# MoE token gather: high/low split of the normalised activations moved ahead of the first expert quarter, with changed pools and engines for the two halves

A Trainium2 kernel in Tile, reviewed for correctness before it was run.

## The reference

~~~python
import math
import numpy as np
import jax
import jax.numpy as jnp
from jax import lax
D_MODEL = 1024
BATCH = 1
SEQ = 256
DEPTH = 2
SB_HEADS = 8
SB_HEAD_DIM = 64
SB_WIDTH = SB_HEADS * SB_HEAD_DIM
SSM_WIDTH = D_MODEL - SB_WIDTH
SSM_GROUP = 16
SSM_GROUPS = SSM_WIDTH // SSM_GROUP
SSM_STATE = 64
Q_BLOCK = 128
NSA_HEADS = 16
NSA_KV_HEADS = 4
NSA_HEAD_DIM = 64
CMP_LEN = 32
CMP_STRIDE = 16
CMP_HIDDEN = 256
SEL_LEN = 64
SEL_TOP = 8
WINDOW = 512
SEL_Q_CHUNK = 32
ROPE_THETA = 10000.0
FORCE_BONUS = 1e4
NEG = -1e30
N_EXPERTS = 16
N_GROUPS = 4
EXPERTS_PER_GROUP = N_EXPERTS // N_GROUPS
TOP_K = 2
D_EXPERT = 512
ALPHA = (2 * DEPTH) ** 0.25
BETA = (8 * DEPTH) ** -0.25
LN_EPS = 1e-5
kernel_name = 'hybrid_stickbreak_s5_nsa_grouped_moe_deepnorm'
def layer_norm(x, g, b):
    xf = x.astype(jnp.float32)
    mu = jnp.mean(xf, axis=-1, keepdims=True)
    var = jnp.mean(jnp.square(xf - mu), axis=-1, keepdims=True)
    return ((xf - mu) * lax.rsqrt(var + LN_EPS) * g + b).astype(x.dtype)
def rope_tables(pos, dim):
    inv = ROPE_THETA ** (-jnp.arange(0, dim, 2, dtype=jnp.float32) / dim)
    ang = pos.astype(jnp.float32)[:, None] * inv[None, :]
    return jnp.cos(ang), jnp.sin(ang)
def apply_rope(x, cos, sin):
    x1, x2 = jnp.split(x.astype(jnp.float32), 2, axis=-1)
    c = cos[None, :, None, :]
    s = sin[None, :, None, :]
    return jnp.concatenate([x1 * c - x2 * s, x1 * s + x2 * c], axis=-1).astype(x.dtype)
def stick_breaking_attention(q, k, v):
    B, L, H, d = q.shape
    scale = d ** -0.5
    outs = []
    for i in range(L // Q_BLOCK):
        q0 = i * Q_BLOCK
        kend = q0 + Q_BLOCK
        z = jnp.einsum('bqhd,bkhd->bhqk', q[:, q0:kend], k[:, :kend]).astype(jnp.float32) * scale
        t = q0 + jnp.arange(Q_BLOCK)
        s = jnp.arange(kend)
        mask = s[None, :] < t[:, None]
        log_1mb = jnp.where(mask, -jax.nn.softplus(z), 0.0)
        after = lax.cumsum(log_1mb, axis=3, reverse=True) - log_1mb
        w = jnp.where(mask, jnp.exp(jax.nn.log_sigmoid(z) + after), 0.0)
        outs.append(jnp.einsum('bhqk,bkhd->bqhd', w.astype(v.dtype), v[:, :kend]))
    return jnp.concatenate(outs, axis=1)
def _ssm_combine(e1, e2):
    a1r, a1i, b1r, b1i = e1
    a2r, a2i, b2r, b2i = e2
    return (a2r * a1r - a2i * a1i,
            a2r * a1i + a2i * a1r,
            a2r * b1r - a2i * b1i + b2r,
            a2r * b1i + a2i * b1r + b2i)
def s5_ssm(u, lam_re, lam_im, log_dt, b_re, b_im, c_re, c_im, d_skip):
    Bsz, L, W = u.shape
    uf = u.astype(jnp.float32).reshape(Bsz, L, SSM_GROUPS, SSM_GROUP)
    dt = jnp.exp(log_dt.astype(jnp.float32))[:, None]
    lr = lam_re.astype(jnp.float32)
    li = lam_im.astype(jnp.float32)
    mag = jnp.exp(lr * dt)
    a_re = mag * jnp.cos(li * dt)
    a_im = mag * jnp.sin(li * dt)
    den = lr * lr + li * li
    nr = a_re - 1.0
    f_re = (nr * lr + a_im * li) / den
    f_im = (a_im * lr - nr * li) / den
    br = b_re.astype(jnp.float32)
    bi = b_im.astype(jnp.float32)
    bb_re = f_re[..., None] * br - f_im[..., None] * bi
    bb_im = f_re[..., None] * bi + f_im[..., None] * br
    bu_re = jnp.einsum('blgh,gph->lbgp', uf, bb_re)
    bu_im = jnp.einsum('blgh,gph->lbgp', uf, bb_im)
    shp = (L, 1, SSM_GROUPS, SSM_STATE)
    elems = (jnp.broadcast_to(a_re[None, None], shp), jnp.broadcast_to(a_im[None, None], shp), bu_re, bu_im)
    _, _, xr, xi = lax.associative_scan(_ssm_combine, elems, axis=0)
    y = (jnp.einsum('ghp,lbgp->blgh', c_re.astype(jnp.float32), xr)
         - jnp.einsum('ghp,lbgp->blgh', c_im.astype(jnp.float32), xi))
    y = y.reshape(Bsz, L, W) + d_skip.astype(jnp.float32) * u.astype(jnp.float32)
    return y.astype(u.dtype)
def even_mixer(x, w_in, lam_re, lam_im, log_dt, b_re, b_im, c_re, c_im, d_skip, w_glu, w_out):
    B, L, _ = x.shape
    proj = x @ w_in
    q, k, v, u = jnp.split(proj, [SB_WIDTH, 2 * SB_WIDTH, 3 * SB_WIDTH], axis=-1)
    shp = (B, L, SB_HEADS, SB_HEAD_DIM)
    o_a = stick_breaking_attention(q.reshape(shp), k.reshape(shp), v.reshape(shp)).reshape(B, L, SB_WIDTH)
    y = s5_ssm(u, lam_re, lam_im, log_dt, b_re, b_im, c_re, c_im, d_skip)
    h = jax.nn.gelu(y)
    o_b = h * jax.nn.sigmoid(h @ w_glu)
    return jnp.concatenate([o_a, o_b], axis=-1) @ w_out
def compress_blocks(t, pos_emb, w1, w2, starts):
    B, L, G, d = t.shape
    idx = jnp.asarray((starts[:, None] + np.arange(CMP_LEN)[None, :]).astype(np.int32))
    blk = t[:, idx] + pos_emb[:, None, :]
    flat = jnp.moveaxis(blk, 3, 2).reshape(B, idx.shape[0], G, CMP_LEN * d)
    return jax.nn.gelu(flat @ w1) @ w2
def nsa_mixer(x, w_in, cmp_pos_k, cmp_w1_k, cmp_w2_k, cmp_pos_v, cmp_w1_v, cmp_w2_v, w_out):
    B, L, _ = x.shape
    H, G, d = NSA_HEADS, NSA_KV_HEADS, NSA_HEAD_DIM
    R = H // G
    scale = d ** -0.5
    kvw = G * d
    proj = x @ w_in
    cuts = [H * d + i * kvw for i in range(7)]
    q, kc, vc, ks, vs, kw, vw, gate = jnp.split(proj, cuts, axis=-1)
    pos = jnp.arange(L)
    cos, sin = rope_tables(pos, d)
    q = apply_rope(q.reshape(B, L, H, d), cos, sin).reshape(B, L, G, R, d)
    kc, vc, ks, vs, kw, vw = [a.reshape(B, L, G, d) for a in (kc, vc, ks, vs, kw, vw)]
    ks = apply_rope(ks, cos, sin)
    kw = apply_rope(kw, cos, sin)
    M = (L - CMP_LEN) // CMP_STRIDE + 1
    cmp_start = np.arange(M) * CMP_STRIDE
    cmp_end = cmp_start + CMP_LEN - 1
    k_cmp = compress_blocks(kc, cmp_pos_k, cmp_w1_k, cmp_w2_k, cmp_start)
    c_cos, c_sin = rope_tables(jnp.asarray(cmp_end.astype(np.int32)), d)
    k_cmp = apply_rope(k_cmp, c_cos, c_sin)
    v_cmp = compress_blocks(vc, cmp_pos_v, cmp_w1_v, cmp_w2_v, cmp_start)
    s_c = jnp.einsum('blgrd,bmgd->blgrm', q, k_cmp).astype(jnp.float32) * scale
    valid_c = (jnp.asarray(cmp_end.astype(np.int32))[None, :] <= pos[:, None])[None, :, None, None, :]
    p_c = jnp.where(valid_c, jax.nn.softmax(jnp.where(valid_c, s_c, NEG), axis=-1), 0.0)
    o_c = jnp.einsum('blgrm,bmgd->blgrd', p_c.astype(v_cmp.dtype), v_cmp)
    NB = L // SEL_LEN
    n_sel = min(SEL_TOP, NB)
    sel_start = np.arange(NB) * SEL_LEN
    ov = ((cmp_start[:, None] < sel_start[None, :] + SEL_LEN)
          & (cmp_start[:, None] + CMP_LEN > sel_start[None, :])).astype(np.float32)
    imp = jnp.einsum('blgrm,mn->blgn', p_c, jnp.asarray(ov))
    blk = jnp.arange(NB)
    cur = pos // SEL_LEN
    valid_s = blk[None, :] * SEL_LEN <= pos[:, None]
    forced = (blk[None, :] == 0) | (blk[None, :] == cur[:, None]) | (blk[None, :] == cur[:, None] - 1)
    score = jnp.where(valid_s[None, :, None, :],
                      imp + jnp.where(forced, FORCE_BONUS, 0.0)[None, :, None, :], NEG)
    _, sel_idx = lax.top_k(score, n_sel)
    ks_t = ks.reshape(B, NB, SEL_LEN, G, d).transpose(0, 3, 1, 2, 4)
    vs_t = vs.reshape(B, NB, SEL_LEN, G, d).transpose(0, 3, 1, 2, 4)
    b_ix = jnp.arange(B)[:, None, None, None]
    g_ix = jnp.arange(G)[None, None, :, None]
    def sel_chunk(c):
        q0 = c * SEL_Q_CHUNK
        qc = lax.dynamic_slice_in_dim(q, q0, SEL_Q_CHUNK, axis=1)
        ic = lax.dynamic_slice_in_dim(sel_idx, q0, SEL_Q_CHUNK, axis=1)
        kg = ks_t[b_ix, g_ix, ic]
        vg = vs_t[b_ix, g_ix, ic]
        s = jnp.einsum('bcgrd,bcgnsd->bcgrns', qc, kg).astype(jnp.float32) * scale
        kpos = ic[..., None] * SEL_LEN + jnp.arange(SEL_LEN)
        tq = q0 + jnp.arange(SEL_Q_CHUNK)
        mask = (kpos <= tq[None, :, None, None, None])[:, :, :, None]
        s = jnp.where(mask, s, NEG).reshape(B, SEL_Q_CHUNK, G, R, n_sel * SEL_LEN)
        p = jax.nn.softmax(s, axis=-1).reshape(B, SEL_Q_CHUNK, G, R, n_sel, SEL_LEN)
        return jnp.einsum('bcgrns,bcgnsd->bcgrd', p.astype(vg.dtype), vg)
    o_s = lax.map(sel_chunk, jnp.arange(L // SEL_Q_CHUNK))
    o_s = jnp.moveaxis(o_s, 0, 1).reshape(B, L, G, R, d)
    span = WINDOW + Q_BLOCK
    kw_pad = jnp.pad(kw, ((0, 0), (WINDOW, 0), (0, 0), (0, 0)))
    vw_pad = jnp.pad(vw, ((0, 0), (WINDOW, 0), (0, 0), (0, 0)))
    def win_block(i):
        q0 = i * Q_BLOCK
        qb = lax.dynamic_slice_in_dim(q, q0, Q_BLOCK, axis=1)
        kb = lax.dynamic_slice_in_dim(kw_pad, q0, span, axis=1)
        vb = lax.dynamic_slice_in_dim(vw_pad, q0, span, axis=1)
        s = jnp.einsum('bqgrd,bkgd->bqgrk', qb, kb).astype(jnp.float32) * scale
        kpos = q0 - WINDOW + jnp.arange(span)
        tq = q0 + jnp.arange(Q_BLOCK)
        mask = ((kpos[None, :] <= tq[:, None]) & (kpos[None, :] > tq[:, None] - WINDOW)
                & (kpos[None, :] >= 0))
        s = jnp.where(mask[None, :, None, None, :], s, NEG)
        p = jax.nn.softmax(s, axis=-1)
        return jnp.einsum('bqgrk,bkgd->bqgrd', p.astype(vb.dtype), vb)
    o_w = lax.map(win_block, jnp.arange(L // Q_BLOCK))
    o_w = jnp.moveaxis(o_w, 0, 1).reshape(B, L, G, R, d)
    g = jax.nn.sigmoid(gate.astype(jnp.float32)).reshape(B, L, G, R, 3).astype(x.dtype)
    o = g[..., 0:1] * o_c + g[..., 1:2] * o_s + g[..., 2:3] * o_w
    return o.reshape(B, L, H * d) @ w_out
def moe_ffn(x, w_router, b_router, w1, w3, w2):
    B, L, D = x.shape
    xt = x.reshape(B * L, D)
    n_tok = xt.shape[0]
    aff = jax.nn.sigmoid((xt @ w_router).astype(jnp.float32))
    sel = aff + b_router.astype(jnp.float32)
    grp = sel.reshape(n_tok, N_GROUPS, EXPERTS_PER_GROUP)
    grp_score = lax.top_k(grp, 2)[0].sum(-1)
    g_idx = jnp.argmax(grp_score, axis=-1)
    in_grp = jnp.take_along_axis(grp, g_idx[:, None, None], axis=1)[:, 0]
    _, loc = lax.top_k(in_grp, TOP_K)
    e_idx = g_idx[:, None] * EXPERTS_PER_GROUP + loc
    w_sel = jnp.take_along_axis(aff, e_idx, axis=1)
    w_sel = w_sel / jnp.sum(w_sel, axis=-1, keepdims=True)
    gates = jnp.sum(jax.nn.one_hot(e_idx, N_EXPERTS, dtype=jnp.float32) * w_sel[..., None], axis=1).astype(x.dtype)
    y = jnp.zeros_like(xt)
    for e in range(N_EXPERTS):
        h = jax.nn.silu(xt @ w1[e]) * (xt @ w3[e])
        y = y + gates[:, e:e + 1] * (h @ w2[e])
    return y.reshape(B, L, D)
def setup_inputs(seed: int = 0) -> dict:
    key = jax.random.key(seed)
    keys = iter(jax.random.split(key, 48))
    def nrm(shape, scale):
        return jax.random.normal(next(keys), shape, jnp.float32) * scale
    def gain():
        return 1.0 + nrm((D_MODEL,), 0.02)
    def bias():
        return nrm((D_MODEL,), 0.02)
    D = D_MODEL
    nsa_in = NSA_HEADS * NSA_HEAD_DIM + 6 * NSA_KV_HEADS * NSA_HEAD_DIM + 3 * NSA_HEADS
    inp = {}
    inp['x'] = nrm((BATCH, SEQ, D), 1.0)
    inp['w_in_0'] = nrm((D, 3 * SB_WIDTH + SSM_WIDTH), D ** -0.5)
    inp['ssm_lam_re'] = -0.5 + nrm((SSM_GROUPS, SSM_STATE), 0.01)
    inp['ssm_lam_im'] = math.pi * jnp.arange(SSM_STATE, dtype=jnp.float32)[None, :] + nrm((SSM_GROUPS, SSM_STATE), 0.01)
    inp['ssm_log_dt'] = jax.random.uniform(next(keys), (SSM_GROUPS,), jnp.float32, math.log(1e-3), math.log(1e-1))
    inp['ssm_b_re'] = nrm((SSM_GROUPS, SSM_STATE, SSM_GROUP), (2 * SSM_GROUP) ** -0.5)
    inp['ssm_b_im'] = nrm((SSM_GROUPS, SSM_STATE, SSM_GROUP), (2 * SSM_GROUP) ** -0.5)
    inp['ssm_c_re'] = nrm((SSM_GROUPS, SSM_GROUP, SSM_STATE), SSM_STATE ** -0.5)
    inp['ssm_c_im'] = nrm((SSM_GROUPS, SSM_GROUP, SSM_STATE), SSM_STATE ** -0.5)
    inp['ssm_d'] = 1.0 + nrm((SSM_WIDTH,), 0.1)
    inp['w_glu'] = nrm((SSM_WIDTH, SSM_WIDTH), SSM_WIDTH ** -0.5)
    inp['w_out_0'] = nrm((D, D), BETA * D ** -0.5)
    inp['ln_mix_g_0'] = gain()
    inp['ln_mix_b_0'] = bias()
    inp['ln_ffn_g_0'] = gain()
    inp['ln_ffn_b_0'] = bias()
    inp['w1_0'] = nrm((N_EXPERTS, D, D_EXPERT), D ** -0.5)
    inp['w3_0'] = nrm((N_EXPERTS, D, D_EXPERT), D ** -0.5)
    inp['w2_0'] = nrm((N_EXPERTS, D_EXPERT, D), BETA * D_EXPERT ** -0.5)
    inp['w_in_1'] = nrm((D, nsa_in), D ** -0.5)
    inp['cmp_pos_k'] = nrm((CMP_LEN, NSA_HEAD_DIM), 0.1)
    inp['cmp_w1_k'] = nrm((CMP_LEN * NSA_HEAD_DIM, CMP_HIDDEN), (CMP_LEN * NSA_HEAD_DIM) ** -0.5)
    inp['cmp_w2_k'] = nrm((CMP_HIDDEN, NSA_HEAD_DIM), CMP_HIDDEN ** -0.5)
    inp['cmp_pos_v'] = nrm((CMP_LEN, NSA_HEAD_DIM), 0.1)
    inp['cmp_w1_v'] = nrm((CMP_LEN * NSA_HEAD_DIM, CMP_HIDDEN), (CMP_LEN * NSA_HEAD_DIM) ** -0.5)
    inp['cmp_w2_v'] = nrm((CMP_HIDDEN, NSA_HEAD_DIM), CMP_HIDDEN ** -0.5)
    inp['w_out_1'] = nrm((NSA_HEADS * NSA_HEAD_DIM, D), BETA * (NSA_HEADS * NSA_HEAD_DIM) ** -0.5)
    inp['ln_mix_g_1'] = gain()
    inp['ln_mix_b_1'] = bias()
    inp['ln_ffn_g_1'] = gain()
    inp['ln_ffn_b_1'] = bias()
    inp['w1_1'] = nrm((N_EXPERTS, D, D_EXPERT), D ** -0.5)
    inp['w3_1'] = nrm((N_EXPERTS, D, D_EXPERT), D ** -0.5)
    inp['w2_1'] = nrm((N_EXPERTS, D_EXPERT, D), BETA * D_EXPERT ** -0.5)
    inp['w_router'] = nrm((D, N_EXPERTS), D ** -0.5)
    inp['b_router'] = nrm((N_EXPERTS,), 0.01)
    return inp
def reference(x, w_in_0, ssm_lam_re, ssm_lam_im, ssm_log_dt, ssm_b_re, ssm_b_im, ssm_c_re, ssm_c_im, ssm_d,
              w_glu, w_out_0, ln_mix_g_0, ln_mix_b_0, ln_ffn_g_0, ln_ffn_b_0, w1_0, w3_0, w2_0,
              w_in_1, cmp_pos_k, cmp_w1_k, cmp_w2_k, cmp_pos_v, cmp_w1_v, cmp_w2_v, w_out_1,
              ln_mix_g_1, ln_mix_b_1, ln_ffn_g_1, ln_ffn_b_1, w1_1, w3_1, w2_1,
              w_router, b_router):
    even_params = (w_in_0, ssm_lam_re, ssm_lam_im, ssm_log_dt, ssm_b_re, ssm_b_im, ssm_c_re, ssm_c_im,
                   ssm_d, w_glu, w_out_0)
    odd_params = (w_in_1, cmp_pos_k, cmp_w1_k, cmp_w2_k, cmp_pos_v, cmp_w1_v, cmp_w2_v, w_out_1)
    ln_params = ((ln_mix_g_0, ln_mix_b_0, ln_ffn_g_0, ln_ffn_b_0),
                 (ln_mix_g_1, ln_mix_b_1, ln_ffn_g_1, ln_ffn_b_1))
    experts = ((w1_0, w3_0, w2_0), (w1_1, w3_1, w2_1))
    h = x
    for layer in range(DEPTH):
        if layer % 2 == 0:
            m = even_mixer(h, *even_params)
        else:
            m = nsa_mixer(h, *odd_params)
        g_m, b_m, g_f, b_f = ln_params[layer]
        h = layer_norm(ALPHA * h + m, g_m, b_m)
        h = layer_norm(ALPHA * h + moe_ffn(h, w_router, b_router, *experts[layer]), g_f, b_f)
    return h
_drawn_inputs = setup_inputs
def setup_inputs(seed=0):
    import zlib
    import numpy as np
    out = dict(_drawn_inputs(seed))
    spreads = {}
    factors = {'ssm_lam_re': 64.0,
     'ssm_log_dt': 24.296,
     'ssm_b_im': 23.016,
     'ssm_c_im': 28.408,
     'cmp_pos_k': 8.0,
     'ln_ffn_g_1': 8.629,
     'ln_ffn_b_1': 8.136,
     'ssm_lam_im': 8.0,
     'ssm_b_re': 8.0,
     'ssm_c_re': 8.0,
     'cmp_pos_v': 3.529}
    for name, (base, spread) in spreads.items():
        noise = np.random.default_rng([zlib.crc32(name.encode()), seed]).standard_normal(out[name].shape)
        drawn = base * np.exp(spread * noise) if base else spread * noise
        out[name] = jnp.asarray(drawn.astype(out[name].dtype))
    for name, factor in factors.items():
        out[name] = (out[name] * factor).astype(out[name].dtype)
    return out
~~~

## The kernel before

This version passed the check below.

Parts that the change does not touch are left out, as marked.

~~~python
import math
import numpy as np
import concourse.bacc as bacc
import concourse.bass as bass
import concourse.tile as tile
from concourse import mybir
from concourse.bass_utils import run_bass_kernel_spmd
F32 = mybir.dt.float32
F32R = mybir.dt.float32r
BF = mybir.dt.bfloat16
I32 = mybir.dt.int32
U32 = mybir.dt.uint32
AF = mybir.ActivationFunctionType
ALU = mybir.AluOpType
AX = mybir.AxisListType
P = 128
D = 1024
KC = D // P
T = 256
NE = 16
DE = 512
SL = 64
LIMIT = SL
ALPHA = (2 * 2) ** 0.25
EPS = 1e-5
BIG = 1e30
MAGIC = 12582912.0
RS = (1.50209848, 1.66719475, 1.24933281)
NOSYNC = mybir.DependencyInfo(mybir.DependencyClass.NoSync, mybir.DependencyReason.DATA)
NU = 20
NS = 3
N2 = 9
WARM = 3
ORD = {mybir.EngineType.PE}
WARM0 = 5
WARM2 = 2
LAG = 2
PSC = (lambda h: False, lambda h: True)
OV = 3
LATE = (8, 10)
LATE_S = 11
FIRST = 2
IN_S = 20
CT = (3, 10)
CAP = (5, 9, 19, 20, 10, 14, 12, 10)
class K:
    def __init__(self, ctx, tc, a):
        self.tc, self.nc, self.a = tc, tc.nc, a
        self.const = ctx.enter_context(tc.tile_pool(name="const", bufs=1))
        self.wk = ctx.enter_context(tc.tile_pool(name="wk", bufs=1))
        self.psp = ctx.enter_context(tc.tile_pool(name="ps", bufs=1, space=bass.MemoryType.PSUM))
        self.drp = ctx.enter_context(tc.tile_pool(name="dr", bufs=1, space=bass.MemoryType.DRAM))
        self.R = self.ident = self.lmv = None
        self.mx = self.const.tile([1, 2], F32, name="mx")
        self.mxi = self.const.tile([1, 1], I32, name="mxi")
# ... lines 56 to 71 left out
    def sb(self, shape, dt=F32, tag=None, bufs=1):
        return self.wk.tile(shape, dt, tag=tag, bufs=bufs, name=self.uid(tag))
# ... lines 74 to 79 left out
    def mm(self, shape=(P, 512), dt=F32):
        return self.psp.tile(list(shape), dt, tag="mm", bufs=4, name=self.uid("mm"))
    def acc(self, shape=(P, 512), dt=F32):
        return self.psp.tile(list(shape), dt, tag="acc", bufs=4, name=self.uid("acc"))
    def table(self, name):
        return self.tc.keep_in_program_order(self.nc.scalar.preload_act_table_set(name))
    def follow(self, ins, first):
        self.tc.add_manual_dep(ins.ins, first.ins.name, NOSYNC, reason="order")
# ... lines 88 to 147 left out
    def split(self, x, shape=None):
        n = x.shape[-1]
        s = self.s([P, 2, n], F32R)
        a = self.nc.scalar.activation(s[:, 0], x, AF.Copy)
        if self.behind is not None:
            self.follow(a, self.behind)
        self.mark = self.nc.vector.tensor_tensor(s[:, 1], x, s[:, 0].bitcast(F32), ALU.subtract)
        if self.cut is not None:
            self.follow(self.mark, self.cut)
# ... lines 157 to 175 left out
    def pack(self, name, dt, parts, t=None):
        if t is None:
            t = self.const.tile([P, sum(math.prod(sh) for sh in parts)], dt, name="c_" + name)
# ... lines 179 to 182 left out
        o, r = 0, []
        for sh in parts:
            m = math.prod(sh)
            v = t[:, o:o + m]
# ... lines 187 to 214 left out
    def ln_scale(self, t):
# ... lines 216 to 224 left out
        def square():
            for j in range(t.stop - t.start):
                c = slice(j, j + 1)
                v.scalar_tensor_tensor(q[:, c], y[:, c], ve[:, c], y[:, c], ALU.mult, ALU.mult)
        square()
# ... lines 230 to 235 left out
    def ln_part(self, n, out, t, h, on_act):
        mv, _, y, _, nm = self.lmv
        c = slice(h * 512, h * 512 + 512)
        if on_act:
            self.nc.scalar.activation(n[:, t, c], out[h][t], AF.Identity, bias=nm[:, t:t + 1], scale=y[:, t:t + 1])
        else:
            self.behind = self.nc.vector.tensor_scalar(n[:, t, c], out[h][t], mv[:, t, 0:1], y[:, t:t + 1], ALU.subtract, ALU.mult)
    def busy(self, x, n):
        pt = self.mm()
# ... lines 245 to 248 left out
    def ln_close(self, out):
        self.busy(self.c512, WARM)
        n = self.n0
        if n is None:
            n = self.u([P, 2, D])
            self.ln_scale(slice(0, 2))
            for h in range(2):
                for t in range(2):
                    self.ln_part(n, out, t, h, t == 1)
        else:
            self.ln_scale(slice(1, 2))
            for h in range(2):
                self.ln_part(n, out, 1, h, h == 1)
        self.n0 = self.lmv = None
        return n
    def ln_first(self, out):
        self.n0 = n = self.u([P, 2, D])
        self.ln_scale(slice(0, 1))
        for h in range(2):
            self.ln_part(n, out, 0, h, True)
    def ln_transpose(self, li, n, store=None):
        nc = self.nc
        hT = self.u([P, KC, T])
        for k in range(KC):
            pt = self.acc() if k in (4, 5) else self.mm()
            for t in range(2):
                nc.tensor.transpose(pt[:, t * P:(t + 1) * P], n[:, t, k * P:(k + 1) * P], self.ident)
            self.scaled(hT[:, k], pt[:, 0:T], li, k, k % 2)
            if store is not None and k % 2:
                nc.sync.dma_start(store[:, k - 1:k + 1], hT[:, k - 1:k + 1])
        return hT
    def scaled(self, o, x, li, k, on_act):
        g, b = self.ln_cols[:, li, 0, k:k + 1], self.ln_cols[:, li, 1, k:k + 1]
        if on_act:
            self.last_act = self.nc.scalar.activation(o, x, AF.Identity, bias=b, scale=g)
# ... lines 284 to 344 left out
    def gates(self, layer):
        nc = self.nc
        self.routed = nc.vector.tensor_reduce(self.mx[:, layer:layer + 1], self.rk[0:1, 64:64 + NE], AX.X, ALU.max)
        self.follow(self.routed, self.hot)
        if layer == 1:
            nc.vector.tensor_tensor(self.mx[:, 0:1], self.mx[:, 0:1], self.mx[:, 1:2], ALU.max)
            nc.vector.tensor_copy(self.mxi, self.mx[:, 0:1])
        if self.R is None:
            self.R = self.const.tile([P, 2, P + 2 * NE], F32R, name="R")
            for t in range(2):
                nc.scalar.activation(self.R[:, t, 0:P], self.ident, AF.Copy)
        w = self.sb([P, 2, NE], tag="gw")
        self.follow(nc.vector.tensor_tensor(w, self.aff, self.mb, ALU.mult), self.hot)
        s = self.sb([P, 2], tag="gsum")
        nc.vector.tensor_reduce(s, w, AX.X, ALU.add)
        nc.vector.reciprocal(s, s)
        g = self.sb([P, 2, NE], tag="gate")
        nc.vector.tensor_tensor(g, w, s[:, :, None].broadcast_to([P, 2, NE]), ALU.mult)
        if self.full:
            ov = self.sb([P, 2, NE], tag="gov")
            nc.vector.scalar_tensor_tensor(ov, self.kk, float(SL), g, ALU.is_ge, ALU.mult)
            self.gov = ov
        gh, gl = self.R[:, :, P:P + NE], self.R[:, :, P + NE:]
        nc.vector.tensor_copy(gh, g)
        nc.vector.tensor_tensor(gl, g, gh.bitcast(F32), ALU.subtract)
    def one_hot(self, q):
        G = self.b2([P, 2, 4, SL], F32R)
        for t in range(2):
            self.hot = self.nc.vector.tensor_tensor(G[:, t], self.iota[:, None, 0:SL].broadcast_to([P, 4, SL]),
                                         self.kk[:, t, q * 4:q * 4 + 4, None].broadcast_to([P, 4, SL]), ALU.is_equal)
        return G
    def gather(self, li, G, ns, xe, ks):
        nc = self.nc
        m = len(ns)
        for k in ks:
            pg = self.mm()
            for i in range(2 * m):
                t, x = i // m, ns[i % m]
                g = G[:, t].rearrange("p e s -> p (e s)")
                nc.tensor.matmul(pg[:, 0:T], x[:, t, k * P:(k + 1) * P], g.bitcast(F32) if m == 1 else g,
                                 start=(i == 0), stop=(i == 2 * m - 1))
            self.scaled(xe[:, k].rearrange("p e s -> p (e s)"), pg[:, 0:T], li, k, k % 2)
    def moe(self, li, layer, n, hT):
        nc = self.nc
        logits = self.route(hT, layer)
        for _ in LATE:
            self.issue_late()
        ns = (n,)
        out = [[self.acc() for _ in range(2)] for _ in range(2)]
        for half in range(2):
            self.tail = self.residual(hT, out, half, True, logits)
        self.busy(self.c512[:, 0:T], WARM2)
        self.issue(CAP[2] + 1)
        G, xe = self.one_hot(0), self.s([P, KC, 4, SL])
        self.cap = CAP[3]
        def up(h, e, ks):
            for k in ks:
                w = self.halves()
                for c in range(2):
                    self.mark = nc.tensor.matmul(h[c * 64:(c + 1) * 64], xe[:, k, e + c], w[c],
                                                 start=(k == 0), stop=(k == KC - 1))
                if k % 2:
                    self.issue()
            return h
        def gate_t(G, p):
            e = (p % 2) * 2
            pst = self.mm()
            pt = pst[:, 0:2 * (P + 2 * NE)].rearrange("p (t n) -> p t n", t=2)
            for t in range(2):
                nc.tensor.matmul(pt[:, t], G[:, t, e:e + 2].rearrange("p e s -> p (e s)"), self.R[:, t], start=(t == 0),
                                 stop=(t == 1), skip_group_check=True)
            sT = self.b2((P, T), F32R)
            nc.vector.tensor_copy(sT.rearrange("p (t n) -> p t n", t=2), pt[:, :, 0:P])
            gs = self.sb([P, 1], tag="gslot", bufs=2)
            for c in range(2):
                s = slice(c * 64, c * 64 + 64)
                g4 = pt[s, :, P:].rearrange("p t (x e) -> p t x e", x=2)[:, :, :, 2 * p + c]
                nc.vector.tensor_reduce(gs[s], g4, AX.XY, ALU.add)
            return sT, gs
        def down(p, half, hx, sT, gs, amid=None):
            y = self.mm()
            for f in range(4):
                if f == 2 and amid is not None:
                    amid()
                w = self.half()
                for c in range(2):
                    self.mark = nc.tensor.matmul(y[c * 64:(c + 1) * 64], hx[:, f, c * 64:(c + 1) * 64], w[:, c * 512:c * 512 + 512],
                                                 start=(f == 0), stop=(f == 3))
                if f % 2:
                    self.issue()
            yh, yl = self.b2(dt=F32R), self.b2(dt=F32R)
            nc.scalar.activation(yh, y, AF.Copy, scale=gs)
            nc.vector.scalar_tensor_tensor(yl, y, gs, yh.bitcast(F32), ALU.mult, ALU.subtract)
            def add():
                for j, yy in enumerate((yh, yl)):
                    for t in range(2):
                        self.tail = nc.tensor.matmul(out[half][t], sT[:, t * P:(t + 1) * P], yy, start=False,
                                                     stop=(p == 7 and j == 1), skip_group_check=True)
                        self.follow(self.tail, self.mark)
                if p == 7:
                    self.ln_half(out, half)
            return add
        def parts(n):
            nh, nl = self.s([P, 2, D], F32R), self.u([P, 2, D], F32R)
            for t in range(2):
                nc.scalar.activation(nh[:, t], n[:, t], AF.Copy)
                nc.gpsimd.tensor_tensor(nl[:, t], n[:, t], nh[:, t].bitcast(F32), ALU.subtract)
            return nh, nl
        self.gather(li, G, ns, xe, range(FIRST))
        h1 = self.mm()
        for k in range(0, KC, 2):
            h1 = up(h1, 0, range(k, k + 2))
            if FIRST + k < KC:
                self.gather(li, G, ns, xe, range(FIRST + k, min(FIRST + k + 2, KC)))
        self.gates(layer)
        rest = []
        with self.tc.manual_schedule(engines=ORD):
            for p in range(NE // 2):
                e = (p % 2) * 2
                if p == 6 and layer == 0:
                    self.nsa_consts()
                if p > 5:
                    self.cap = CAP[p]
                if e == 0 and p < 6:
                    Gn = self.one_hot(p // 2 + 1)
                sg = self.b2((P, DE))
                nc.scalar.activation(sg, h1, AF.Silu)
                if p == 1:
                    ns = parts(n)
                h3 = up(self.mm(), e, range(2))
                while rest:
                    rest.pop(0)()
                h3 = up(h3, e, range(2, KC))
                sT, gs = gate_t(G, p)
                for f2 in range(2):
                    s = slice(f2 * 256, f2 * 256 + 256)
                    nc.vector.tensor_tensor(sg[:, s], sg[:, s], h3[:, s], ALU.mult)
                if p % 2 and p < 6:
                    self.gather(li, Gn, ns, xe, range(KC))
                    G = Gn
                if p == OV and self.full:
                    self.overflow(li, layer, ns, out)
                if p < 7:
                    h1 = up(self.mm(), (e + 2) % 4, range(4))
                ph = self.mm()
                hx = self.b2((P, 4, P))
                for f in range(4):
                    nc.tensor.transpose(ph[:, f * P:(f + 1) * P], sg[:, f * P:(f + 1) * P], self.ident)
                nc.vector.tensor_copy(hx.rearrange("p f s -> p (f s)"), ph)
                if p < 7:
                    h1 = up(h1, (e + 2) % 4, range(4, KC))
                else:
                    rest.append(down(6, 1, *last))
                add = down(p, 0, hx, sT, gs)
                while rest and p < 7:
                    rest.pop(0)()
                if p == 6:
                    last = hx, sT, gs
                    rest.append(add)
                elif p == 7:
                    rest.append(down(p, 1, hx, sT, gs, add))
                else:
                    rest.append(down(p, 1, hx, sT, gs))
                    add()
        for add in rest:
            add()
        return out
    def overflow(self, li, layer, ns, out):
        nc, tc = self.nc, self.tc
        w = self.a[f"moe_{layer}"].rearrange("(x y) p (k c f) -> x y p k c f", x=8, k=2, c=2)
        gt = self.sb([P, 2, 2], tag="ov_g")
        room = [self.b2() for _ in range(2)]
        for r in room:
            self.follow(nc.gpsimd.memset(r[:, 0:1], 0.0), self.routed)
        hh, pieces = ([r[:, j * P:j * P + P] for j in range(4)] for r in room)
        n, hT = pieces[:2]
        with tc.For_i(0, NE // 2, 1) as pair:
            nc.vector.tensor_copy(gt, self.gov[:, :, bass.ds(pair * 2, 2)])
            for c in range(2):
                for t in range(2):
                    for f in range(4):
                        ps, pt = [self.mm() for _ in range(2)], self.mm()
                        for k in range(KC):
                            s = slice(k * P, k * P + P)
                            nc.vector.tensor_tensor(n, ns[0][:, t, s].bitcast(F32), ns[1][:, t, s].bitcast(F32), ALU.add)
                            nc.tensor.transpose(pt[:, 0:P], n, self.ident)
                            self.scaled(hT, pt[:, 0:P], li, k, False)
                            for which in range(2):
                                src = w[bass.ds(pair, 1), which * 4 + k // 2, :, k % 2, c, f * P:(f + 1) * P]
                                nc.gpsimd.dma_start(pieces[2 + which], src.rearrange("o p f -> (o p) f"))
                                nc.tensor.matmul(ps[which][:, 0:P], pieces[2 + which], hT, start=(k == 0), stop=(k == KC - 1))
                        nc.scalar.activation(hh[f], ps[0][:, 0:P], AF.Silu)
                        nc.vector.tensor_tensor(hh[f], hh[f], ps[1][:, 0:P], ALU.mult)
                    for half in range(2):
                        for q in range(4):
                            pp, s = self.mm(), slice(q * P, q * P + P)
                            for f in range(4):
                                src = w[bass.ds(pair, 1), 8 + half * 2 + f // 2, :, f % 2, c, s]
                                nc.gpsimd.dma_start(pieces[f], src.rearrange("o p f -> (o p) f"))
                                nc.tensor.matmul(pp[:, 0:P], hh[f], pieces[f], start=(f == 0), stop=(f == 3))
                            nc.vector.tensor_scalar(n, pp[:, 0:P], gt[:, t, c:c + 1], None, ALU.mult)
                            nc.tensor.matmul(out[half][t][:, s], self.ident, n, start=False, stop=False, skip_group_check=True)
    def cmul(self, eng, o, x, y, t, sign=1):
        sub, add = (ALU.subtract, ALU.add) if sign == 1 else (ALU.add, ALU.subtract)
        eng.tensor_tensor(t[0], x[0], y[0], ALU.mult)
        eng.tensor_tensor(t[1], x[1], y[1], ALU.mult)
# ... lines 551 to 554 left out
    def s5_tables(self, load_x, room):
        nc = self.nc
        v, g = nc.vector, nc.gpsimd
        NP = 16
        us, ua, ub = self.u(), self.u(), self.u()
# ... lines 560 to 565 left out
        nc.sync.dma_start(bc, self.a["s5_bc"])
        lr, li, ldt = par[:, 0], par[:, 1], par[:, 2]
        cols = us[:, 0:960].rearrange("p (n a) -> p n a", a=NP)
        ints = us.bitcast(I32)[:, 1424:1456].rearrange("p (n a) -> p n a", a=NP)
# ... lines 570 to 584 left out
        def stt(a, sc, b, op0, op1, o=None):
            o = new() if o is None else o
            v.scalar_tensor_tensor(o, a, sc, b, op0, op1)
            return o
        add, mul, sub = ALU.add, ALU.mult, ALU.subtract
        def rnd(x, f):
            m = ts(x, f, MAGIC, mul, add)
# ... lines 592 to 612 left out
        tt(dt, e2, mul, o=dt)
        th = tt(li, dt, mul)
        x = tt(lr, dt, mul)
        em, e1, e2 = exp_parts(x)
        mag = stt(em, 1.0, e1, add, mul)
        tt(mag, e2, mul, o=mag)
        E = tt(e1, e2, mul)
# ... lines 620 to 642 left out
        den = tt(lr, lr, mul)
        tt(li, li, mul, o=t1)
        tt(den, t1, add, o=den)
        v.reciprocal(den, den)
        fre = tt(nr, lr, mul)
        tt(aim, li, mul, o=t1)
        tt(fre, t1, add, o=fre)
        tt(fre, den, mul, o=fre)
        fim = tt(aim, lr, mul)
        tt(nr, li, mul, o=t1)
        tt(fim, t1, sub, o=fim)
        tt(fim, den, mul, o=fim)
# ... lines 655 to 693 left out
    def s5_turns(self):
        nc, s5 = self.nc, self.s5
        v, g = nc.vector, nc.gpsimd
        rot, rb, trb, dec = s5["rot"], s5["rb"], s5["trb"], s5["dec"]
        w = lambda x: x[:, :, None].broadcast_to([P, 16, 32])
        A, B, M = trb[:, 0], trb[:, 1], rb[:, 0]
# ... lines 700 to 702 left out
        v.tensor_scalar(M, M, 0.5 / math.pi, MAGIC, ALU.mult, ALU.add)
        v.tensor_scalar(M, M, MAGIC, None, ALU.subtract)
        for c in (-6.28125, -1.93500518798828125e-3, -3.019915981956752864e-7):
            v.scalar_tensor_tensor(A, M, c, A, ALU.mult, ALU.add)
# ... lines 707 to 710 left out
        self.logs = self.table("natural_log_exp_and_others")
        self.follow(nc.scalar.activation(dec, w(s5["d8"]), AF.Copy), self.logs)
        g.memset(dec[:, :, 0:1], 0.0)
        nc.scalar.activation(B, B, AF.Square)
        v.tensor_scalar(rot[:, 0], B, -2.0, 1.0, ALU.mult, ALU.add)
        x, y, t = (rot[:, 0], rot[:, 1]), (w(s5["are"]), w(s5["aim"])), (trb[:, 0], trb[:, 1])
        for o, (a, b), op in ((rb[:, 0], (0, 1), ALU.subtract), (rb[:, 1], (1, 0), ALU.add)):
            v.tensor_tensor(t[0], x[a], y[0], ALU.mult)
            v.tensor_tensor(t[1], x[b], y[1], ALU.mult)
            v.tensor_tensor(o, t[0], t[1], op)
    def s5_powers(self, pw, x, xr, out, room):
        nc = self.nc
        sh = [P, 8, 8, 16]
        for ri in range(2):
            tmp = room.rearrange("p a n -> p (a n)").rearrange("p (q a d h) -> p q a d h", q=2, a=8, d=8)
            for q in range(2):
                s = slice(q * 8, q * 8 + 8)
                bx = lambda y: y[:, s, ri, None, :].broadcast_to(sh)
                bp = lambda j: pw[:, j, s, :, None].broadcast_to(sh)
# ... lines 730 to 733 left out
    def s5_kernel(self, ca, bd):
        nc, s5 = self.nc, self.s5
        nc.gpsimd.memset(bd, 0.0)
        for g in range(2):
            s = slice(g * 64, g * 64 + 64)
            nc.scalar.activation(bd[s, :, :, g * 16:g * 16 + 16], s5["bb"][s], AF.Copy)
        pk = self.mm()
        for k4 in range(4):
            for ri in range(2):
                for q in range(4):
                    pr = k4 * 4 + q
                    nc.tensor.matmul(pk[q * 32:q * 32 + 32, k4 * P:k4 * P + P], bd[:, pr, ri],
                                     ca[ri][:, pr].rearrange("p d h -> p (d h)"), start=(ri == 0), stop=(ri == 1),
                                     skip_group_check=True, tile_position=(0, q * 32))
        ks = self.b2([P, 4, P])
        nc.scalar.activation(ks.rearrange("p k n -> p (k n)"), pk, AF.Copy)
        nc.gpsimd.tensor_tensor(ks[:, :, 0:16], ks[:, :, 0:16], self.s5dd, ALU.add)
        kds = []
        for kh in range(2):
            kd = self.drp.tile([16, 16, P], F32, name=f"kd{kh}")
            nc.sync.dma_start(kd.rearrange("h (g k) n -> g h (k n)", g=8),
                                ks[:, kh * 2:kh * 2 + 2].rearrange("p k n -> p (k n)"))
            kds.append(kd)
        return kds
# ... lines 758 to 762 left out
    def s5_transpose(self, x, o):
        nc = self.nc
        for q in range(4):
            pt = self.mm()
            for j in range(4):
                nc.tensor.transpose(pt[:, j * P:j * P + P], x[:, q * 4 + j].rearrange("p d h -> p (d h)"), self.ident)
            nc.scalar.activation(o[:, q * 4:q * 4 + 4].rearrange("p a n -> p (a n)"), pt, AF.Copy)
    def s5_inputs(self, U, w1t):
        ps = [self.mm() for _ in range(2)]
# ... lines 772 to 778 left out
    def s5_states(self, ps, X, tmp):
# ... lines 780 to 783 left out
        C, S = f(s5["rot"][:, 0]), f(s5["rot"][:, 1])
# ... lines 785 to 791 left out
        yield
        half(x1, ps[::-1], (C, S), 0, 1, ALU.subtract, (t0, t1))
        yield
        nc.gpsimd.memset(X[:, :, :, 0:1], 0.0)
        v.tensor_tensor_scan(t0, f(s5["dec"]), x0, 0.0, ALU.mult, ALU.add)
        yield
# ... lines 798 to 800 left out
        r = (rb[:, 0, :, 0:31], rb[:, 1, :, 0:31])
        half(X[:, 0, :, 1:32], y, r, 0, 1, ALU.subtract, t)
        yield
        half(X[:, 1, :, 1:32], y, r, 1, 0, ALU.add, t)
        yield
    def s5_output(self, U, X, kts, ca, zy):
        nc = self.nc
        Y, yT = zy[:, 0:1024], zy[:, 1024:2048].rearrange("p (i n) -> p i n", i=8)
        def part(g):
            py = self.mm()
            s = slice(g * 64, g * 64 + 64)
            for m in range(4):
                for st in range(3):
# ... lines 814 to 822 left out
            ys, t = self.b2(), self.b2()
            nc.scalar.activation(ys, py, AF.Copy)
            v = lambda x: x.rearrange("p (m i h) -> p m i h", m=4, i=8)
            self.gelu_tanh(ys, Y.rearrange("p (i m g h) -> p g m i h", i=8, m=4, g=2)[:, g], t, v)
# ... lines 827 to 830 left out
        for b in range(2):
# ... lines 832 to 838 left out
            else:
                nc.scalar.activation(o, pz, AF.Copy)
        yield yT
    def proj_T(self, w, xT, ps):
        for k in range(KC):
            self.mark = self.nc.tensor.matmul(ps, w[:, k * P:k * P + P], xT[:, k], start=(k == 0), stop=(k == KC - 1))
    def split_x(self, xT, eng):
        xs = [self.u([P, KC, T], F32R) for _ in range(2)]
        for k in range(0, KC, 4):
            s = slice(k, k + 4)
            self.behind = self.nc.scalar.activation(xs[0][:, s], xT[:, s], AF.Copy)
            self.cut = eng.tensor_tensor(xs[1][:, s], xT[:, s], xs[0][:, s].bitcast(F32), ALU.subtract)
        return xs
    def job_T(self, xs, evac):
# ... lines 853 to 908 left out
    def mixer0(self):
# ... lines 910 to 926 left out
        for kt in kts:
            nc.gpsimd.memset(kt, 0.0)
        self.s5_tables(load_x, uu[:, 0])
        self.issue(2)
# ... lines 931 to 935 left out
        U = uu[:, 1].rearrange("p (g k c) -> p g k c", g=8, k=4)
        V = vx[:, 0].rearrange("p (t n) -> p t n", t=2)
        X = vx[:, 1].rearrange("p (r a c) -> p r a c", r=2, a=16)
        def u_out(j):
            def f(ps):
                nc.scalar.activation(uS[:, :, j], ps[:, 0:T].rearrange("p (c i) -> p i c", i=8), AF.Copy)
                if j == 3:
                    ud = self.drp.tile([8, P, P], F32, name="ud")
# ... lines 944 to 961 left out
        def k_out(j):
            return lambda ps: nc.scalar.activation(kT[:, j], ps[:, 0:T], AF.Copy)
        def q_out(j):
            return lambda ps: nc.scalar.activation(qT[:, j], ps[:, 0:T], AF.Copy, scale=0.125)
        for j in range(4):
            cols(u_out(j))
# ... lines 968 to 976 left out
        for t in range(2):
            nc.scalar.activation(V[:, t], pv[t], AF.Copy)
        S, W, O = self.stick(qT, kT, V, oa)
        kq = lambda j: (cols(k_out(j)), cols(q_out(j)))
# ... lines 981 to 1012 left out
        for k in range(4):
            h = [hs[:, x, k].rearrange("p (c i) -> p c i", i=8) for x in range(2)]
            nc.scalar.activation(h[0], hb[:, k], AF.Copy)
            nc.vector.tensor_tensor(h[1], hb[:, k], h[0].bitcast(F32), ALU.subtract)
        pg = [self.mm() for _ in range(2)]
        def glu(i):
# ... lines 1019 to 1027 left out
        for j in range(4):
# ... lines 1029 to 1031 left out
            nc.vector.tensor_tensor(z8, z8, hb[:, j], ALU.mult)
            nc.scalar.activation(ob[:, 0, j], z, AF.Copy)
            nc.vector.tensor_tensor(ob[:, 1, j], z, ob[:, 0, j].bitcast(F32), ALU.subtract)
        self.jobs(self.jobs_out(lhs, ((4, 0), (4, 1)), out))
        return out
    def stick(self, qT, kT, V, oa):
        nc = self.nc
        st = {}
        def scores(h):
            s = slice((h % 2) * 64, (h % 2) * 64 + 64)
            z = self.acc()
            k, q = kT[s, h // 2], qT[s, h // 2]
# ... lines 1044 to 1063 left out
        def values(hp):
            o = self.mm()
            for kb in range(2):
                for c in range(2):
# ... lines 1068 to 1071 left out
                    nc.tensor.matmul(d, V[:, kb, h * 64:h * 64 + 64], r, start=(kb == 0), stop=(kb == 1), skip_group_check=True)
            nc.scalar.activation(oa[:, 0, hp], o[:, 0:T], AF.Copy)
            nc.vector.tensor_tensor(oa[:, 1, hp], o[:, 0:T], oa[:, 0, hp].bitcast(F32), ALU.subtract)
        return scores, weights, values
    def nsa_consts(self):
# ... lines 1077 to 1080 left out
    def rope(self, x, t, scaled):
# ... lines 1082 to 1089 left out
        nc.vector.tensor_tensor(b[:, :, 1], x4[:, :, 0], s3, ALU.mult)
        nc.gpsimd.tensor_tensor(a[:, :, 0], a[:, :, 0], b[:, :, 0], ALU.subtract)
        nc.gpsimd.tensor_tensor(a[:, :, 1], a[:, :, 1], b[:, :, 1], ALU.add)
        return a.rearrange("p h a d -> p (h a d)")
    def turn(self, x):
# ... lines 1095 to 1098 left out
    def mixer1(self, hT):
# ... lines 1100 to 1103 left out
        LT = [lt[:, kv] for kv in range(2)]
        nc.gpsimd.memset(lt, 0.0)
        def window(i):
            kv, j = i // 2, i % 2
            def f(ps):
                for c in range(2):
                    for l2 in range(2):
                        for half in range(2):
                            src = ps[c * 64:c * 64 + 64, half * 16:half * 16 + 240].rearrange(
                                "p (m l a) -> p l m a", l=8, a=2)[:, :, :, l2]
                            s, lp = slice(l2 * 64, l2 * 64 + 64), slice(half * 8, half * 8 + 8)
                            v.tensor_tensor(LT[kv][s, lp, j * 2 + c, 0:15], src,
                                            self.pos[s, kv, lp, None].broadcast_to([64, 8, 15]), ALU.add)
# ... lines 1117 to 1125 left out
        KB = small[:, 96:224].rearrange("p (j x c m) -> p j x c m", j=2, x=2, c=2)
        BB = small[:, 256:512].rearrange("p (j n) -> p j n", j=2)
# ... lines 1128 to 1137 left out
        V = vh[:, 0].rearrange("p (t n) -> p t n", t=2)
        kl = [self.b2((P, 2, T), F32R) for _ in range(2)]
        rows = (slice(0, 64), slice(64, P))
        turned = {}
        def k_out(t, ps):
            turned["k", t] = self.rope(ps, t, 0)
        def k_turn(t):
            pt = self.turn(turned["k", t]).rearrange("p (b j) n -> p j b n", b=2)
            n = slice(t * P, t * P + P)
            for c, s in enumerate(rows):
                nc.scalar.activation(kk[s, c, :, :, n], pt[s], AF.Copy)
                for j in range(2):
                    v.tensor_tensor(kl[j][s, :, n], pt[s, j], kk[s, c, j, :, n].bitcast(F32), ALU.subtract)
                nc.scalar.activation(kk[rows[1 - c], c, :, :, n], pt[s], AF.Copy)
        js = [self.job_T(xs, window(i)) for i in (1, 2, 3)] + self.jobs_tok(xs, k_out, self.acc)
        g3 = js[3][0]
# ... lines 1154 to 1165 left out
        hid, tg = self.b2((P, 256)), self.b2((P, 256))
        nc.scalar.activation(hid, ph[:, 0:256], AF.Copy)
        self.gelu_tanh(hid, hid, tg)
        qq = [self.u([P, 2, 4, T], F32R) for _ in range(2)]
# ... lines 1170 to 1173 left out
        def q_turn(j):
            for t in range(2):
                x, n = self.turn(turned[j, t]), slice(t * P, t * P + P)
                for c, s in enumerate(rows):
                    hi = qq[j][s, c, :, n]
                    nc.scalar.activation(hi, x[s], AF.Copy)
                    v.tensor_tensor(qq[j][rows[1 - c], c, :, n], x[s], hi.bitcast(F32), ALU.subtract)
        def compressed():
            pt = self.mm()
# ... lines 1183 to 1185 left out
            v.tensor_copy(hk, pt[:, 0:256].rearrange("p (c n) -> p c n", c=2)[:, :, 0:64])
            nc.gpsimd.memset(vh[:, 1], 0.0)
            hv = vh[:, 1].rearrange("p (x j s r c m) -> p x j s r c m", x=2, j=2, s=2, r=4, c=2)
            pv = pt[:, 0:256].rearrange("p (x n) -> p x n", x=2)[:, :, 64:128].rearrange("p x (j c m) -> p x j c m", j=2, c=2)
# ... lines 1190 to 1203 left out
            v.tensor_tensor(kb_[:, 1], p2[:, 0], cs, ALU.mult)
            v.tensor_tensor(kr[:, 0, 0], kr[:, 0, 0], kb_[:, 0], ALU.subtract)
            v.tensor_tensor(kr[:, 0, 1], kr[:, 0, 1], kb_[:, 1], ALU.add)
            v.tensor_copy(kr[:, 1], kr[:, 0])
# ... lines 1208 to 1217 left out
            nc.tensor.transpose(pkt[:, 0:64], kr.rearrange("p r a d -> p (r a d)"), self.ident[0:64, 0:64])
            nc.gpsimd.memset(KB, 0.0)
            for c in range(2):
                v.tensor_copy(KB[:, :, c, c], pkt[:, 0:64].rearrange("p (j c m) -> p j c m", j=2, c=2)[:, :, c])
            yield
        js = self.jobs_tok(xs, lambda t, ps: nc.scalar.activation(V[:, t], ps, AF.Copy)) + self.jobs_tok(xs, q_out(0), self.acc)
        js += self.jobs_tok(xs, q_out(1))
        Sc = self.aux[:, 1024:1536].rearrange("p (j t h m) -> p j t h m", j=2, t=2, m=16)
        PcT = self.aux[:, 1536:2048].rearrange("p (j t n) -> p j t n", j=2, t=2)
        def cmp(j):
# ... lines 1228 to 1233 left out
            sq = self.b2((P, T))
            nc.scalar.activation(sq, pq[:, 0:T], AF.Copy)
            pc = self.mm()
            for t in range(2):
                nc.tensor.transpose(pc[:, t * P:t * P + P], sq[:, t * P:t * P + P], self.ident)
            S = Sc[:, j]
# ... lines 1240 to 1244 left out
            v.tensor_reduce(c2, S3, AX.X, ALU.max)
            v.tensor_tensor(S3, S3, c2[:, :, None].broadcast_to([P, 16, 16]), ALU.subtract)
            nc.scalar.activation(S, S, AF.Exp)
            v.tensor_reduce(c2, S3, AX.X, ALU.add)
# ... lines 1249 to 1260 left out
        def head(i, c):
            j, s = i // 4, slice(c * 64, c * 64 + 64)
            h = i * 2 + c
            if c == 0:
                hd["PT"] = self.u()
            PT = hd["PT"][:, 0:1536].rearrange("p (c b n) -> p c b n", c=2, b=2)[:, c]
# ... lines 1267 to 1287 left out
            for t in range(2):
                x, n, pool = pr[t], P * (t + 1), PSC[t](h)
                if pool:
                    nc.gpsimd.tensor_tensor(x, x, sm[:, 2 * t:2 * t + 2, None].broadcast_to([P, 2, n]), ALU.mult)
                    continue
                for b in range(2):
                    v.tensor_scalar(x[:, b], x[:, b], sm[:, 2 * t + b:2 * t + b + 1], None, ALU.mult)
            hd[h] = (pr, PT)
        def turn_p(h):
# ... lines 1297 to 1302 left out
            for b in range(2):
                for kb in range(2):
                    o = (b * 2 + kb) * P
                    nc.tensor.transpose(pt[:, o:o + P], pr[1][:, b, kb * P:kb * P + P], self.ident)
            nc.scalar.activation(PT[:, :, P:384], pt.rearrange("p (b n) -> p b n", b=2), AF.Copy)
        def values(i):
            j = i // 4
            o = self.mm()
            first = True
            for b in range(2):
                for kb in range(2):
                    for c in range(2):
                        PT = hd[i * 2 + c][1]
# ... lines 1316 to 1320 left out
                    first = False
            s = slice((i % 4) * 32, (i % 4) * 32 + 32)
            nc.tensor.matmul(o[:, 0:T], BB[s, j], PcT[s, j].rearrange("p t n -> p (t n)"), start=False, stop=True,
                             skip_group_check=True, tile_position=((i % 4) * 32, 0))
            nc.scalar.activation(oT[0][:, i], o[:, 0:T], AF.Copy)
            v.tensor_tensor(oT[1][:, i], o[:, 0:T], oT[0][:, i].bitcast(F32), ALU.subtract)
        def attend():
            for n in range(16 + LAG + 2):
# ... lines 1329 to 1366 left out
def layout(**i):
# ... lines 1368 to 1375 left out
    b["fold"] = np.tile(np.eye(32, NE, dtype=np.float32), (4, 1))
# ... lines 1377 to 1406 left out
    kv = w[:, 1024:2560].reshape(D, 6, 4, 64)
    kc, vc, ks, vs, kw, vw = [kv[:, n] for n in range(6)]
    kcv = np.concatenate([kc[:, go].reshape(D, 256), vc[:, go].reshape(D, 256)], 1)
    kcv = kcv.reshape(KC, P, 4, P).transpose(1, 2, 0, 3).reshape(P, 4096)
    nat = lambda m: m.reshape(KC, P, 512).transpose(1, 0, 2).reshape(P, 4096)
    kk = np.concatenate([ks[:, go].reshape(D, 256), kw[:, go].reshape(D, 256)], 1)
    vv = np.concatenate([vs.reshape(D, 256), vw.reshape(D, 256)], 1)
    cw = np.stack([i[f"cmp_w1_{n}"].reshape(4, 4, P, 256) for n in "kv"])
# ... lines 1415 to 1426 left out
    b["ccos"] = np.stack([np.tile(f(ang[ce]), (4, 1)) for f in (np.cos, np.sin)], 1).astype(np.float32)
# ... lines 1428 to 1458 left out
def network(k, a, out):
    k.plan_weights("w_in_0", "moe_0", "w_in_1", "moe_1")
    m = k.mixer0()
    for layer in range(2):
        li = 2 * layer
        k.issue_s()
        n = k.ln_close(m)
# ... lines 1466 to 1481 left out
def build(arrays):
    from contextlib import ExitStack
    nc = bacc.Bacc("TRN2", target_bir_lowering=False, num_devices=1, dynamic_dma_scratch_size=8192)
    a = {n: nc.dram_tensor(n, v.shape, mybir.dt.from_np(v.dtype), kind="ExternalInput").ap()
         for n, v in arrays.items()}
    out = nc.dram_tensor("out", (P, KC, T), F32, kind="ExternalOutput").ap()
# ... lines 1488 to 1497 left out
~~~

## The change

The MoE gather can run as two fast float32r passes when the normalised tokens `n` are split into a rounded high part and a low remainder. Until now the split was made at pair 1, so the whole first quarter of experts was gathered with slow fp32 matmuls. This version makes the high part on ScalarE before the residual and the low part on VectorE in column slices. Only the first `FIRST` column blocks still use plain fp32, and later quarters and the overflow path reuse the same two tiles.

~~~diff
--- before.py
+++ after.py
@@ -388,9 +388,13 @@
         nc = self.nc
         logits = self.route(hT, layer)
         for _ in LATE:
             self.issue_late()
-        ns = (n,)
+        nh, nl = self.u([P, 2, D], F32R), self.u([P, 2, D], F32R)
+        for t in range(2):
+            nc.scalar.activation(nh[:, t], n[:, t], AF.Copy)
+        ns = nh, nl
+        nc.gpsimd.memset(nl[:, 0, 0:1].bitcast(F32), 0.0)
         out = [[self.acc() for _ in range(2)] for _ in range(2)]
         for half in range(2):
             self.tail = self.residual(hT, out, half, True, logits)
         self.busy(self.c512[:, 0:T], WARM2)
@@ -443,20 +447,20 @@
                         self.follow(self.tail, self.mark)
                 if p == 7:
                     self.ln_half(out, half)
             return add
-        def parts(n):
-            nh, nl = self.s([P, 2, D], F32R), self.u([P, 2, D], F32R)
-            for t in range(2):
-                nc.scalar.activation(nh[:, t], n[:, t], AF.Copy)
-                nc.gpsimd.tensor_tensor(nl[:, t], n[:, t], nh[:, t].bitcast(F32), ALU.subtract)
-            return nh, nl
-        self.gather(li, G, ns, xe, range(FIRST))
+        def low(ks):
+            c = slice(ks.start * P, ks.stop * P)
+            nc.vector.tensor_tensor(nl[:, :, c], n[:, :, c], nh[:, :, c].bitcast(F32), ALU.subtract)
+        self.gather(li, G, (n,), xe, range(FIRST))
+        low(range(FIRST, FIRST + 2))
+        low(range(FIRST + 2, KC))
         h1 = self.mm()
         for k in range(0, KC, 2):
             h1 = up(h1, 0, range(k, k + 2))
             if FIRST + k < KC:
                 self.gather(li, G, ns, xe, range(FIRST + k, min(FIRST + k + 2, KC)))
+        low(range(FIRST))
         self.gates(layer)
         rest = []
         with self.tc.manual_schedule(engines=ORD):
             for p in range(NE // 2):
@@ -468,10 +472,8 @@
                 if e == 0 and p < 6:
                     Gn = self.one_hot(p // 2 + 1)
                 sg = self.b2((P, DE))
                 nc.scalar.activation(sg, h1, AF.Silu)
-                if p == 1:
-                    ns = parts(n)
                 h3 = up(self.mm(), e, range(2))
                 while rest:
                     rest.pop(0)()
                 h3 = up(h3, e, range(2, KC))
~~~

## The check

The check is the build for the chip, then a run in the instruction-level simulator with its race detector on. The run must end, and the outputs must be finite and agree with the reference within bounds. The ways it can end:

A. it passes
B. a data race: two accesses to the same memory (SBUF, PSUM or DRAM) that nothing orders, a PSUM bank conflict among them
C. a semaphore race: a wait that different increments can meet, or an increment or clear that is not ordered with a wait and can change what the wait sees
D. deadlock or hang: instructions wait on each other for ever, whether the build finds the cycle, the simulator stops, or the run times out
E. NaN or inf turns up in an output or on the way
F. wrong values: finite, but they differ from the reference by more than the check allows
G. a read of memory that was never written or still holds another tile's data, or an access out of bounds
H. the build refuses the kernel: no space, an operand or instruction that the hardware rules do not allow, or a check of the builder such as low-precision accumulation
I. the chip stops the program with an error

## The review, before the run

**Slots of the `u` tag (first risk).** `NU = 20`. Previously `nh` took an `s` slot and `nl` a `u` slot, both at `p == 1`. Now both are `u` tiles, written after `issue_late` and before `self.issue(CAP[2] + 1)`.

First writes follow code order within a tag. `nh` is claimed by its activation and `nl` by `nc.gpsimd.memset(nl[:, 0, 0:1].bitcast(F32), 0.0)`, so both precede the weights issued later in this function.

The issue helpers are not shown. Suppose the pool is already full at that point, with `n`, `hT` and 18 weight chunks.
- `nh` gets the slot of `hT`, which is free once `residual` has read it. `residual` needs neither new tile.
- `nl` needs one more release. The first gather, over `range(FIRST)`, uses `(n,)`, and `up(h1, 0, range(0, 2))` then consumes weights.
- A chunk holds two k blocks and both halves, 2·2·512·4 B = 8 KiB, which is one `u` slot. That first `up` therefore frees a complete chunk before any gather needs `nl`.

There is no cycle in that case. A cycle needs earlier weights to be already waiting for slots, so that `nh` or `nl` depends on chunk 1. Chunk 1 is consumed only after the k = 2, 3 gather, which reads both tiles. `CAP[2] + 1 = 20`, with one chunk apparently held in `s` (`IN_S`), suggests the pool is exactly full and not oversubscribed.

Later, `nh` and `nl` are last read by the `p == 5` gather, so the lowered caps at p = 6 and 7 and the next LayerNorm see the same occupancy as before. `s` has one tile less.

**Memset dtype (second risk).** It writes one F32 column into a float32r tile that later feeds matmuls. The column lies in block 0, and `low(range(FIRST))` overwrites it with a float32r result before any float32r gather reads block 0. A build check that looks at every writer of the tile, not only the last one, could object. Slot-claiming memsets appear already in `overflow`, but on F32 tiles.

**Uninitialised reads.** The first float32r gathers read blocks 2 to 7. `low(range(FIRST, FIRST + 2))` covers 2 and 3, and `low(range(FIRST + 2, KC))` covers 4 to 7. Blocks 0 and 1 are filled before the `p` loop, ahead of the gathers at p = 1, 3, 5 and of `overflow` at p = 3. `nh` is fully written for both t.

**Ordering.** The writers are ScalarE (`nh`), GpSimd then VectorE (`nl`); the readers are TensorE and VectorE. All go through tiles, so Tile supplies the RAW and WAW waits, including memset against `low(range(FIRST))`. `n` is held until the last `low`, which is traced after its last gather.

**PSUM.** `gather` still takes one `mm` bank at a time while `h1` holds one. With `m == 2` it makes four matmuls, start at i = 0 and stop at i = 3. This is the same group the later quarters already ran.

**Shapes and operands.** `n[:, :, c]`, `nh[:, :, c].bitcast(F32)` and `nl[:, :, c]` agree: [128, 2, 256] or [128, 2, 512]. A VectorE subtract with float32r output is already used in `split`. All inputs start at partition 0. `G` is float32r and the `m == 2` branch passes it without a bitcast.

**Numerics.** One-hot selection of high plus low reproduces `n` nearly to fp32, and three of the four quarters already did this. Only experts 0 to 3 change, at rounding level.

**NoSync edges.** No new instruction sets `hot`, `mark`, `behind` or `tail`, so the `follow` edges stay as they were.

Least trust: the claim of the two `u` slots, together with the F32 memset that makes it for `nl`.

Chances: A 66%, B 2%, C 1%, D 13%, E 1%, F 3%, G 2%, H 11%, I 1%.

Forecast: A

## The result

The version passed the check.

## An earlier try

An earlier version of this change deadlocked:

~~~text
DeadlockException: Deadlock detected!
Tile u_173_1330 (needed by I-1370, InstTensorTensor from kernel.py::452) is waiting for a slot of tag 'u' of pool 'wk' (bufs=20); all of that tag's slots are held by u_110_997, u_116_1040, u_123_1116, u_127_1151, u_128_1166, u_129_1168, u_130_1170, u_131_1172, u_132_1174, u_133_1176, u_134_1178, u_135_1180, u_137_1184, u_138_1186, u_179_1356, u_76_660, u_79_728, u_80_730, u_81_732, u_82_734.
Tile b2_198_1449 (needed by I-1450, InstTensorTensor from kernel.py::373) is waiting for a slot of tag 'b2' of pool 'wk' (bufs=9); all of that tag's slots are held by b2_164_1313, b2_165_1314, b2_166_1315, b2_167_1316, b2_168_1321, b2_169_1322, b2_170_1323, b2_171_1324, b2_180_1358.
Tile s_181_1361 (needed by I-1365, InstTensorScalarPtr from kernel.py::285) is waiting for a slot of tag 's' of pool 'wk' (bufs=3); all of that tag's slots are held by s_136_1182, s_144_1217, s_172_1329.
If the tiles on a line above must be live at the same time, raise bufs= for their tag or give some of them another tag.
  line 1495, in kernel: r = run_bass_kernel_spmd(build(arrays), [arrays], core_ids=[0])
[cut]
~~~

From that version to this one:

~~~diff
--- before.py
+++ after.py
@@ -383,22 +383,23 @@
                 g = G[:, t].rearrange("p e s -> p (e s)")
                 nc.tensor.matmul(pg[:, 0:T], x[:, t, k * P:(k + 1) * P], g.bitcast(F32) if m == 1 else g,
                                  start=(i == 0), stop=(i == 2 * m - 1))
             self.scaled(xe[:, k].rearrange("p e s -> p (e s)"), pg[:, 0:T], li, k, k % 2)
     def moe(self, li, layer, n, hT):
         nc = self.nc
         logits = self.route(hT, layer)
         for _ in LATE:
             self.issue_late()
-        nh, nl = self.s([P, 2, D], F32R), self.u([P, 2, D], F32R)
+        nh, nl = self.u([P, 2, D], F32R), self.u([P, 2, D], F32R)
         for t in range(2):
             nc.scalar.activation(nh[:, t], n[:, t], AF.Copy)
         ns = nh, nl
+        nc.gpsimd.memset(nl[:, 0, 0:1].bitcast(F32), 0.0)
         out = [[self.acc() for _ in range(2)] for _ in range(2)]
         for half in range(2):
             self.tail = self.residual(hT, out, half, True, logits)
         self.busy(self.c512[:, 0:T], WARM2)
         self.issue(CAP[2] + 1)
         G, xe = self.one_hot(0), self.s([P, KC, 4, SL])
         self.cap = CAP[3]
         def up(h, e, ks):
             for k in ks:
~~~

## Which parts matter

Each of these was run through the same check:

- the change without its part at lines 459 to 459 (from `self.gates(layer)`) of the kernel before: read memory that it had not written, or went out of bounds ("RuntimeError: Attempt to read data for sbuf tensor u_173_1330 (id: 122) accessed memory that's potentially conflicting with /   - u_76_660 (line 73, ")

## Why

**The two slot queues decide this change.** The earlier try differs in only two lines: `nh` came from `self.s`, and `nl` had no memset. It deadlocked when built.

The tile numbers fit the code order of `moe`: `nh` 172, `nl` 173, four `acc` tiles, one `mm` in `busy`, `u_179_1356` from `self.issue(CAP[2] + 1)`, `b2_180_1358` from `one_hot(0)`, and `xe` as `s_181_1361`.

- **Tag `s`, three slots.** `nh` (`s_172_1329`) is written by the ScalarE copies, before `xe` is first written in the gather over `range(FIRST)`. `s_136_1182` and `s_144_1217` held the other two slots, so `xe` had none. `nh` is read by every later gather, so it cannot be released before `xe` exists.
- **Tag `u`, twenty slots.** `u_179_1356` is first written by `issue`, ahead of the first `low`, where `nl` is first written. `nl` then found all twenty held. At this point in the code the next step that gives back weight tiles is `up`, which reads `xe`; `down` comes later.
- **Tag `b2`.** The waiter `b2_198_1449` is a later `one_hot`, behind both of the others in code order. It is a consequence.

**What the passing version does.** `nh` moves to `u`, which leaves the third `s` slot for `xe`. `nc.gpsimd.memset(nl[:, 0, 0:1].bitcast(F32), 0.0)` makes the first write of `nl` precede `self.issue(CAP[2] + 1)`.

The memset probably does not find a free slot; it takes a place in the queue. In the run without `low(range(FIRST))`, the bytes of `u_173_1330` conflict with `u_76_660`, a tile that was still held in the deadlock. So `nl` receives a slot whose release the earlier try never reached.

That fits `u_76_660` being the first weight chunk. `overflow` views a chunk as two `k` blocks, so `up(h1, 0, range(0, 2))` finishes one. That `up` needs only `xe` blocks 0 and 1, which are gathered from `(n,)` without `nl`. On that reading the first `FIRST` blocks have to stay plain fp32.

**The small slip.** On the same reading, with `nh` in `u` but no memset, the tile from `issue` would take that first release and `nl` would need the second chunk. That chunk is finished by the `up` on blocks 2 and 3, which needs a gather that reads `nl`: a cycle. Not run. Gathering block 0 from `ns` would close a cycle in the same way. Not run.

**Coverage of `nl`.** Blocks 2 and 3, then 4 to 7, are written before the gathers that read them. The first quarter never reads blocks 0 and 1 of `nl`, but the gathers at p = 1, 3 and 5 run over `range(KC)`. `low(range(FIRST))` fills them first. Without it the simulator refused the read: "Attempt to read data for sbuf tensor u_173_1330". The single memset column is no substitute, and that `low` overwrites it.

**Order and numbers.** ScalarE, GpSimd, VectorE and TensorE meet only on tiles, so their waits are generated. The two-pass gather in float32r is the path that the later quarters already used, and the outputs stayed within bounds.

**Not settled.** The two edits after the deadlock were made together, so no run shows either alone. The issue helpers are not printed, so the contents of `u_76_660`, `s_136_1182` and `s_144_1217` are inferred or unknown.

## On a chip

The pass covers the slot order, the coverage of `nl` and the simulator's own float32r arithmetic; nothing shown says how silicon rounds the float32r copy into `nh`. The VectorE page warns of hangs where two SBUF inputs start in different quadrants, and in `low` both start at partition 0, so that case does not arise. No run shown gives a speed on a chip.

## The review in hindsight

The forecast was right. The deciding step was the walk through the `u` tag: both first writes precede the later weights, and "That first `up` therefore frees a complete chunk before any gather needs `nl`." The part-out run supports it, since `nl` lands on bytes of `u_76_660`, a tile still held in the earlier deadlock. The review also named the cycle to fear, with `nl` depending on chunk 1.

The paragraph on uninitialised reads was right: it says that blocks 0 and 1 are filled before the `p` loop, and the run without `low(range(FIRST))` shows that this fill is needed.

Tag `s` got little attention: the review notes one chunk apparently held there and says "`s` has one tile less.", which is right for this version, but it does not say why that matters. `xe` takes an `s` slot in this same function, and `NS = 3`. The earlier try shows that `nh` in `s` left `xe` without one, so the choice of pool for `nh` mattered too; no run compares it with the memset. The second risk, an F32 memset into a float32r tile, did not materialise: the build accepted it.

## What to carry to other kernels

When a long-lived tile is moved earlier, count every tag it could take, and list in code order who first writes each tag between the new place and the old one. A tile() call holds nothing: a tile whose first write comes after a prefetch into the same tag stands behind that prefetch in the queue. A small write can take the earlier place, but it does not initialise the tile, so check that every slice a later full-range loop reads is written.
